# A change to a kernel

A Trainium2 kernel in raw Bass. Each change is traced through the code before it is run; then its result is given, and at the end why.

## The inputs

From the reference program:

~~~python
D_MODEL = 1024
BATCH = 1
SEQ = 512
DEPTH = 1
DEC_BATCH = 8
DEC_SEQ = 1
PAST_LEN = 1024
PAGE_SIZE = 128
HEAD_DIM = 64
HEADS_PER_GROUP = 4
ATTN_GROUPS = ((128, 1), (512, 4), (2048, 16))
N_GROUPS = 3
N_ATTN_HEADS = HEADS_PER_GROUP * N_GROUPS
ATTN_WIDTH = N_ATTN_HEADS * HEAD_DIM
ATTN_OUT_WIDTH = HEADS_PER_GROUP * HEAD_DIM
BAND_BLOCK = 128
CONV_WIDTH = D_MODEL // 2
CONV_K = 3
N_EXPERT_GROUPS = 4
EXPERTS_PER_GROUP = 8
N_EXPERTS = N_EXPERT_GROUPS * EXPERTS_PER_GROUP
TOP_K_IN_GROUP = 2
EXPERT_FF = D_MODEL // 4
IN_COLS = 3 * ATTN_WIDTH + 3 * CONV_WIDTH + 2 * D_MODEL
RMS_EPS = 1e-6
kernel_name = 'hybrid_dilated_shortconv_hmoe_step'
_drawn_inputs = setup_inputs
def setup_inputs(seed: int = 0) -> dict:
    key = jax.random.key(seed)
    ks = jax.random.split(key, 28)
    def nrm(k, shape, scale):
        return scale * jax.random.normal(k, shape, jnp.float32)
    def kv_shape(window):
        return (DEPTH, DEC_BATCH, min(window, PAST_LEN), 2, HEADS_PER_GROUP, HEAD_DIM)
    return {
        'x_prompt': nrm(ks[0], (BATCH, SEQ, D_MODEL), 1.0),
        'x_sample': nrm(ks[1], (DEC_BATCH, DEC_SEQ, D_MODEL), 1.0),
        'cache_kv_w128': nrm(ks[2], kv_shape(ATTN_GROUPS[0][0]), 1.0),
        'cache_kv_w512': nrm(ks[3], kv_shape(ATTN_GROUPS[1][0]), 1.0),
        'cache_kv_w2048': nrm(ks[4], kv_shape(ATTN_GROUPS[2][0]), 1.0),
        'cache_conv': nrm(ks[5], (DEPTH, DEC_BATCH, CONV_K - 1, CONV_WIDTH), 1.0),
        'c_prompt': nrm(ks[6], (BATCH, D_MODEL), 1.0),
        'c_sample': nrm(ks[7], (DEC_BATCH, D_MODEL), 1.0),
        'g_mix': 1.0 + nrm(ks[8], (DEPTH, D_MODEL), 0.02),
        'w_ada': nrm(ks[9], (DEPTH, D_MODEL, 6 * D_MODEL), 0.5 * D_MODEL ** -0.5),
        'b_ada': nrm(ks[10], (DEPTH, 6 * D_MODEL), 0.02),
        'w_in': nrm(ks[11], (DEPTH, D_MODEL, IN_COLS), D_MODEL ** -0.5),
        'conv_w': nrm(ks[12], (DEPTH, CONV_K, CONV_WIDTH), CONV_K ** -0.5),
        'w_pa': nrm(ks[13], (DEPTH, ATTN_OUT_WIDTH, D_MODEL), ATTN_OUT_WIDTH ** -0.5),
        'w_pb': nrm(ks[14], (DEPTH, CONV_WIDTH, D_MODEL), CONV_WIDTH ** -0.5),
        'w_o': nrm(ks[15], (DEPTH, D_MODEL, D_MODEL), D_MODEL ** -0.5),
        'g_ffn': 1.0 + nrm(ks[16], (DEPTH, D_MODEL), 0.02),
        'w_router_group': nrm(ks[17], (DEPTH, D_MODEL, N_EXPERT_GROUPS), D_MODEL ** -0.5),
        'b_router_group': nrm(ks[18], (DEPTH, N_EXPERT_GROUPS), 0.01),
        'w_router_expert': nrm(ks[19], (DEPTH, D_MODEL, N_EXPERTS), D_MODEL ** -0.5),
        'b_router_expert': nrm(ks[20], (DEPTH, N_EXPERTS), 0.01),
        'w_gate_e': nrm(ks[21], (DEPTH, N_EXPERTS, D_MODEL, EXPERT_FF), D_MODEL ** -0.5),
        'w_up_e': nrm(ks[22], (DEPTH, N_EXPERTS, D_MODEL, EXPERT_FF), D_MODEL ** -0.5),
        'w_down_e': nrm(ks[23], (DEPTH, N_EXPERTS, EXPERT_FF, D_MODEL), EXPERT_FF ** -0.5),
        'g_final': 1.0 + nrm(ks[24], (D_MODEL,), 0.02),
    }
def setup_inputs(seed=0):
    import zlib
    import numpy as np
    out = dict(_drawn_inputs(seed))
    spreads = {}
    factors = {'cache_kv_w128': 4.087,
     'cache_kv_w512': 2.921,
     'g_ffn': 4.638,
     'b_router_group': 8.0,
     'b_router_expert': 8.0,
     'g_final': 2.814}
    for name, (base, spread) in spreads.items():
        noise = np.random.default_rng([zlib.crc32(name.encode()), seed]).standard_normal(out[name].shape)
        drawn = base * np.exp(spread * noise) if base else spread * noise
        out[name] = __import__('jax').numpy.asarray(drawn.astype(out[name].dtype))
    for name, factor in factors.items():
        out[name] = (out[name] * factor).astype(out[name].dtype)
    return out
~~~

## The kernel

This version passes the check below. Parts that the changes do not touch are left out, as marked.

~~~python
from contextlib import ExitStack
import numpy as np
import concourse.bass as bass
from concourse import mybir
F32 = mybir.dt.float32
F32R = mybir.dt.float32r
I32 = mybir.dt.int32
U32 = mybir.dt.uint32
ALU = mybir.AluOpType
ACT = mybir.ActivationFunctionType
AX = mybir.AxisListType
P = 128
D = 1024
KD = D // P
TP = 512
TS = 8
T = TP + TS
NB = TP // P
HALF = T // 2
G, H, DH = 3, 4, 64
AW = G * H * DH
OW = H * DH
CW = D // 2
CF = CW // P
# ... lines 25 to 28 left out
NG, EG = 4, 8
NE = NG * EG
# ... lines 31 to 36 left out
R = 64
RBITS = R.bit_length() - 1
OVER = 2 * T // (R + 1)
NTILE = NE + OVER
# ... lines 41 to 51 left out
NCONV = NQKV + 3 * CF
NEARLY = NCONV + 3
TURNED = (2, 4, 5, 7, 2, 4, 5, 2)
WRING = 2
EUN = 4
# ... lines 57 to 62 stand in the diff
CHUNKS = (((0, 0, 0), (0, 1, 0), (0, 1, 1)), ((0, 2, 1), (0, 2, 2), (0, 3, 2), (0, 3, 3)),
          tuple((1, r, r) for r in range(4)), tuple((2, r, r) for r in range(4)))
# ... lines 65 to 77 left out
def hybrid_step(nc, x_prompt, x_sample, kv0, kv1, kv2, cache_conv, c_prompt, c_sample, g_mix, w_ada0, w_ada, b_ada, w_in,
# ... lines 79 to 81 left out
    with ctx:
        ctx.enter_context(nc.allow_non_contiguous_dma(reason="small vectors"))
        def sem(name):
            return ctx.enter_context(nc.semaphore(name))
# ... lines 86 to 91 left out
        with nc.sbuf_tensor("w_parts", [P, 2, 2, KD, P], F32R) as w_parts, \
                nc.sbuf_tensor("h_parts", [P, 2, KD, T], F32R) as h_parts:
            pass
        near = layout["X"]
        arena = ctx.enter_context(nc.sbuf_tensor("arena", [P, near], F32))
        arena_b = ctx.enter_context(nc.sbuf_tensor("arena_b", [P, at - near], F32))
        def region(name, off, n, rows=P):
            lo = layout[name] + off
            if lo < near:
                assert lo + n <= near
                return arena[0:rows, lo:lo + n]
            return arena_b[0:rows, lo - near:lo - near + n]
        def cube(ap, n):
            return ap.rearrange("p (a b) -> p a b", a=n)
# ... lines 106 to 133 left out
        g8 = region("CT", 0, P, KD)
# ... lines 135 to 142 left out
        crow = region("QK", 4 * D, D, 1 + TS)
        wo0_at = layout["VTOK"] + 5 * AW - 4 * D
# ... lines 145 to 173 left out
        qk_work = 2 * AT * T - 2928
        ys = cube(region("QK", 0, D), YB)
        hTe = cube(region("QK", qk_work + D, D), 2)
        silu = cube(region("QK", qk_work + 2 * D, 2 * P), 2)
        actv = cube(region("QK", qk_work + 2 * D + 2 * P, 2 * P), 2)
        actT = cube(region("QK", qk_work + 2 * D + 4 * P, 2 * P), 2)
        factor = cube(region("QK", 2 * D, D), 2)
# ... lines 181 to 189 stand in the diff
        def take(n, rows=P):
            small[0] += n
            assert small[0] <= 3984, small[0]
# ... lines 193 to 195 left out
        ccT = cube(take(CF * 19), CF)
        gmixT = take(KD)
# ... lines 198 to 205 left out
        ssq = take(8)
        rstd = take(8)
# ... lines 208 to 221 left out
        rbias = etake(NG + NE)
# ... lines 223 to 244 left out
        upper = region("M", 8 * D, P)
        ones = region("M", 8 * D + P, P)
        slot_i = region("M", 8 * D + 2 * P, P)
# ... lines 248 to 253 stand in the diff
            assert late[0] <= KD * T, late[0]
            return region("QK", late[0] - n, n)
        count = etake(NE)
        extra = etake(NE)
        extra_i = etake(NE).bitcast(I32)
        upto = etake(NE)
        before = etake(NE)
# ... lines 261 to 269 left out
        slot_col = cube(etake(6), 2)
        owner_f = etake(OVER)
        owner = etake(OVER).bitcast(I32)
        nover = etake(1).bitcast(I32)
        at_tile = ltake(5 * 2 * NE).rearrange("p (t k e) -> p t k e", t=5, k=2)
        ov_val = ltake(10 * 3 * OVER).rearrange("p (t k v o) -> p t k v o", t=5, k=2, v=3)
        lists = cube(ltake(2 * NTILE).bitcast(I32), 2)
        per_slot = cube(ltake(3 * NTILE), 3)
        ov_slot = oh_slot
        owner_c = region("M", 3 * D + 512, OVER * NE).rearrange("p (o e) -> p o e", o=OVER)
        ps = [ctx.enter_context(nc.psum_tensor(f"bank{i}", [P, 512], F32)) for i in range(8)]
        q_d = nc.dram_tensor("q_scratch", [TS, AW], F32).ap()
        mod_d = nc.dram_tensor("mod_scratch", [1 + TS, 6 * D], F32).ap()
        x_d = nc.dram_tensor("x_scratch", [TP, D], F32).ap()
# ... lines 284 to 289 stand in the diff
        s_ada = [sem(f"s_ada{i}") for i in range(4)]
# ... lines 291 to 298 left out
        s_eg = [sem(f"s_eg{i}") for i in range(SLOTS)]
# ... lines 300 to 308 stand in the diff
        s_mod = sem("s_mod")
        s_sq = sem("s_sq")
# ... lines 311 to 320 left out
        s_wr = sem("s_wr")
# ... lines 322 to 361 left out
        s_x2 = sem("s_x2")
        s_h2 = sem("s_h2")
        s_h2w = [sem(f"s_h2w{i}") for i in range(2)]
        s_h2T = sem("s_h2T")
# ... lines 366 to 372 stand in the diff
        s_pick = sem("s_pick")
# ... lines 374 to 380 left out
        s_hg = [sem(f"s_hg{i}") for i in range(EUN)]
# ... lines 382 to 385 left out
        s_gu = sem("s_gu")
# ... lines 387 to 390 left out
        s_y = sem("s_y")
        s_ye = sem("s_ye")
        s_sc = [sem(f"s_sc{i}") for i in range(EUN)]
# ... lines 394 to 396 left out
        s_moe = sem("s_moe")
# ... lines 398 to 404 stand in the diff
        s_res = sem("s_res")
# ... lines 406 to 440 left out
        plan.append(("turn_u", len(batches)))
# ... lines 442 to 447 stand in the diff
        p_kv = (p_kv128, p_kv512, p_kv2048)
# ... lines 449 to 451 left out
        yp_v = y_prompt[0].rearrange("(t p) d -> t p d", p=P)
# ... lines 453 to 458 stand in the diff
            return k + 2 if k < 4 else k + 3
        def at_least(eng, s, v):
            if not (isinstance(v, int) and v <= 0):
# ... lines 462 to 464 left out
        def _(sp):
# ... lines 466 to 483 left out
            for n in range(WRING, len(ORDER)):
# ... lines 485 to 496 left out
                if n == NCONV + 6:
                    sp.wait_ge(s_pv, NS)
# ... lines 499 to 510 stand in the diff
            sp.wait_ge(s_gfu, 1)
            def load_gate_up(e, slot, half):
                s1 = w_gate_up[e] if isinstance(e, int) else w_gate_up[bass.ds(e, 1)].rearrange("o j p n -> (o j) p n")
                signal = s_eg_last if isinstance(e, int) and e == NE - 1 and half else s_eg[slot]
                sp.dma_start(gu_at[slot][half], s1[half]).then_inc(signal, 16)
            def load_down(e, slot, part):
                s1 = w_down[e] if isinstance(e, int) else w_down[bass.ds(e, 1)].rearrange("o p n -> (o p) n")
# ... lines 518 to 526 left out
            def keep_x(n):
                i = RB[n]
                sp.wait_ge(s_x2, 2 * n + 2)
                if i == 4:
                    sp.dma_start(xs_d, x[0:TS, i]).then_inc(s_xw, 16)
                else:
                    sp.dma_start(x_d[i * P:i * P + P], x[:, i]).then_inc(s_xw, 16)
# ... lines 534 to 547 left out
            sp.wait_ge(s_sq, 15)
# ... lines 549 to 553 left out
            for e in range(SLOTS, NE):
                sp.wait_ge(s_gu, e - SLOTS + 1)
                for half in range(2):
                    load_gate_up(e, e % SLOTS, half)
                if e < DSLOTS:
                    continue
# ... lines 560 to 569 stand in the diff
                with sp.Fori(0, n_over) as o:
                    sp.wait_ge(s_y, o + NE)
                    e = sp.value_load(owner[0:1, bass.ds(o, 1)], min_val=0, max_val=NE - 1)
                    load_gate_up(e, 0, 0)
# ... lines 574 to 585 stand in the diff
            sp.wait_ge(s_res, 4)
            sp.dma_start(ys_v.rearrange("b (c d) -> (b c) d", c=16), tail_in[:, 0]).then_inc(s_out, 16)
            for c in range(2):
                half = slice(512 * c, 512 * (c + 1))
                sp.wait_ge(s_res, 5 + c)
                sp.dma_start(yp_v[3][:, half], res[:, 3, half]).then_inc(s_out, 16)
            sp.wait_ge(s_out, 16 * 6)
        @block.gpsimd
        def _(pool):
# ... lines 595 to 599 left out
            def link(ins):
                own[0] += 1
                ins.then_inc(s_pool, 1)
                pool.wait_ge(s_pool, own[0])
            pool.memset(minus_half, -0.5)
            link(pool.memset(ident, 1.0))
            link(pool.affine_select(out=ident, in_=ident, compare_op=ALU.is_equal, fill=0.0, base=0,
                                    pattern=[[-1, P]], channel_multiplier=1))
            pool.engine_nop().then_inc(s_ident, 1)
            link(pool.iota(nb0, pattern=[[1, 256]], base=-P, channel_multiplier=-1,
                           allow_small_or_imprecise_dtypes=True))
            link(pool.affine_select(out=nb0, in_=nb0, compare_op=ALU.is_ge, fill=-BIG, base=P,
                                    pattern=[[-1, 256]], channel_multiplier=1))
            link(pool.affine_select(out=nb0, in_=nb0, compare_op=ALU.is_ge, fill=-BIG, base=0,
                                    pattern=[[1, 256]], channel_multiplier=-1))
            pool.iota(delta_i, pattern=[[-1, P]], base=P, channel_multiplier=1).then_inc(s_bias, 1)
            link(pool.iota(nb1, pattern=[[DIL[1], P]], base=0, channel_multiplier=-DIL[1],
                           allow_small_or_imprecise_dtypes=True))
            pool.affine_select(out=nb1, in_=nb1, compare_op=ALU.is_ge, fill=-BIG, base=0, pattern=[[-1, P]],
                               channel_multiplier=1).then_inc(s_bias, 1)
# ... lines 620 to 632 left out
            for g in range(G):
# ... lines 634 to 642 left out
                else:
                    vals = p_kv[g][0, 0].rearrange("(i r) a h d -> i r a (h d)", r=DIL[1])[:, :, 1]
                    pool.dma_start(vals, vtok[:, 0:NB, mine]).then_inc(s_kv, 16)
# ... lines 646 to 654 left out
            for j in range(4):
                dst = mod_d.rearrange("r (g j n) -> j r g n", g=3, j=4)[j][:, 1:3]
# ... lines 657 to 662 left out
            for g in range(G):
                if g:
                    pool.wait_ge(s_kqp, g)
                pool.dma_start(qb.rearrange("p (b f) -> p b f", b=TS),
                               q_d[:, g * OW:(g + 1) * OW].rearrange("(o b) f -> o b f", o=1)
                               .to_broadcast([P, TS, OW])).then_inc(s_qr, 16)
            for h in range(H):
                for g in range(G):
                    pool.iota(biasS[:, h, g], pattern=[[DIL[g], P]], base=-DIL[g] * KEYS[g], channel_multiplier=0,
                              allow_small_or_imprecise_dtypes=True)
# ... lines 673 to 682 left out
            pool.wait_ge(s_pT, NS)
            pool.wait_ge(s_smo, 1)
# ... lines 685 to 690 stand in the diff
            pool.dma_start(s_conv[0, :, 1], ustate[2:2 + TS]).then_inc(s_ustw, 16)
            pool.wait_ge(s_ustw, 32)
            pool.wait_ge(s_smo, 1)
            f = dict(allow_small_or_imprecise_dtypes=True)
            pool.iota(iota_e, pattern=[[1, NTILE]], base=0, channel_multiplier=0, **f)
            pool.iota(iota_g.rearrange("p (i g) -> p i g", g=NG), pattern=[[0, EG], [1, NG]], base=0,
                      channel_multiplier=0, **f)
            pool.iota(slot_i.rearrange("p (j s) -> p j s", j=2), pattern=[[0, 2], [1, R]], base=0,
                      channel_multiplier=0, **f)
# ... lines 700 to 711 left out
            link(pool.affine_select(out=first_row, in_=first_row, compare_op=ALU.is_ge, fill=SKIP + 1.0, base=R - 1,
                                    pattern=[[0, 1]], channel_multiplier=-1))
            link(pool.affine_select(out=upper, in_=upper, compare_op=ALU.is_gt, fill=0.0, base=0,
                                    pattern=[[1, P]], channel_multiplier=-1))
            pool.engine_nop().then_inc(s_const, 1)
            for n, i in enumerate(RB):
                inverse_root(5 + n, i)
                pool.wait_ge(s_h2, 2 * n + 2)
                dst = h_d.rearrange("(t j) d -> t (j d)", j=2)[i * P:i * P + rows[i]]
                pool.dma_start(dst, h2t[0:rows[i], n % 2]).then_inc(s_h2w[n % 2], 16)
# ... lines 722 to 726 left out
            last_read, last_written = pool.to_reg(2 * T - 1), pool.to_reg(4 * T - 1)
# ... lines 728 to 731 left out
            def index_of(e, j, which, kept, s):
                if isinstance(e, int):
                    return lists[:, which, e:e + 1]
                pool.tensor_copy(kept[:, j:j + 1], lists[:, which, bass.ds(e, 1)]).then_inc(s, 1)
                apart(s, e - NE + 1)
                return kept[:, j:j + 1]
            def gather(e, j):
                apart(s_t, e - EUN + 1)
                ix = index_of(e, j, 0, gi, s_gx)
                pool.indirect_dma_start(out=hg[:, j], out_offset=None, in_=h_d,
                                        in_offset=bass.IndirectOffsetOnAxis(ap=ix, axis=0),
                                        bounds_check=last_read, oob_is_err=False).then_inc(s_hg[j], 16)
# ... lines 744 to 751 stand in the diff
            for e in range(NE):
                if e + EUN < NE:
                    gather(e + EUN, e % EUN)
                scatter(e, e % EUN)
                if e == 10:
                    link(pool.memset(own_rows, 1.0))
# ... lines 758 to 769 stand in the diff
                    scatter(o + NE, 0)
                    apart(s_sc[0], 16 * o + (16 * (NE // EUN) + 16))
                pool.engine_nop().then_inc(s_moe, 2)
            for n, i in enumerate((0, 1, 4, 2, 3)):
                pool.wait_ge(s_ms, 10 + n + 1)
                pool.tensor_tensor(rstd[:, i:i + 1], rstd[:, i:i + 1], minus_half, ALU.pow).then_inc(s_rstd, 1)
        logits = [ps[1][:, 448:484]] + [ps[0][:, 64 * n:64 * n + NG + NE] for n in range(1, 5)]
# ... lines 777 to 786 left out
        def _(act):
            act.dma_start(crow[0:1], c_prompt).then_inc(s_c, 16)
            act.dma_start(crow[1:1 + TS], c_sample).then_inc(s_c, 16)
            act.dma_start(ccrow[0:2 * TS], cache_conv[0].rearrange("b j c -> (b j) c")).then_inc(s_c, 16)
# ... lines 791 to 797 stand in the diff
                at = 12 * (j % 2)
                act.dma_start(ada_bias[32 * j:32 * j + 1 + TS, at:at + 4].rearrange("p s n -> p (s n)"),
                              b_v[0, j:j + 1].to_broadcast([1 + TS, 512])).then_inc(s_bada, 16)
            for i in range(5):
                act.wait_ge(s_x[i], 16)
                at_least(act, s_sq, i)
                act.activation(region("VTOK", 0, D, rows[i]),
                               x[0:rows[i], i], ACT.Square, accum_out=ssq[0:rows[i], i:i + 1]).then_inc(s_sq, 1)
# ... lines 806 to 810 left out
            def feature(n, s):
# ... lines 812 to 819 left out
                if kind in "vkq":
                    if kind == "v" and s == 0:
                        at_least(act, s_tokT, n - 1)
                    dst = {"v": vst[:, n % 2], "k": kT[:, f], "q": qT[:, f]}[kind]
                    act.activation(dst[:, span], src, ACT.Copy).then_inc(s_feat, 1)
# ... lines 825 to 828 left out
                elif kind in ("ga", "gb"):
# ... lines 830 to 834 left out
                    act.activation(dst[:, span], src, ACT.Sigmoid).then_inc(s_sig, 1)
# ... lines 836 to 894 left out
            for n, i in enumerate(RB):
# ... lines 896 to 898 left out
                for c, total in enumerate((ssq, mx)):
                    half = slice(512 * c, 512 * (c + 1))
                    act.wait_ge(s_x2, 2 * n + c + 1)
                    act.activation(h2t[0:r, n % 2, half], x[0:r, i, half], ACT.Square, scale=1.0 / 32.0,
                                   accum_out=total[0:r, i:i + 1]).then_inc(s_sq, 1)
# ... lines 904 to 911 left out
            def silu_of(e, j):
                b = j % 2
                act.wait_ge(s_gu, e + 1)
                at_least(act, s_am, e - 1)
                act.activation(silu[:, b], ps[2 + b][:, 0:P], ACT.Silu).then_inc(s_si, 1)
# ... lines 917 to 929 left out
            n_over = act.value_load(nover[0:1, 0:1], min_val=0, max_val=OVER)
            with act.If(n_over > 0):
                with act.Fori(0, n_over) as o:
# ... lines 933 to 949 stand in the diff
            own = [0]
            def link(ins):
                own[0] += 1
                ins.then_inc(s_dve, 1)
                dve.wait_ge(s_dve, own[0])
# ... lines 955 to 959 left out
                                     ).then_inc(s_bias, 1)
# ... lines 961 to 970 stand in the diff
                dve.tensor_scalar(rstd[0:r, i:i + 1], ssq[0:r, i:i + 1], 1.0 / D, EPS, ALU.mult, ALU.add).then_inc(s_ms, 1)
                dve.wait_ge(s_rstd, i + 1)
                dve.tensor_scalar(x[0:r, i], x[0:r, i], rstd[0:r, i:i + 1], None, ALU.mult).then_inc(s_xn, 1)
# ... lines 974 to 983 left out
            def first_out(j):
# ... lines 985 to 995 left out
                shift, scale = 32 * j, 64 + 32 * j
# ... lines 997 to 1017 left out
            def by_rows(n):
# ... lines 1019 to 1026 left out
                dve.tensor_copy(dst, sm[0:TS, 0:P]).then_inc(s_tok, 1)
# ... lines 1028 to 1060 left out
            for what, *a in plan:
# ... lines 1062 to 1135 left out
                elif what == "pv_s":
# ... lines 1137 to 1139 left out
                    dve.tensor_reduce(o_own, o_all.rearrange("p b d -> p d b"), AX.X, ALU.add).then_inc(s_self, 1)
                elif what == "join_s":
                    dve.wait_ge(s_join, 1)
                    dve.tensor_copy(attnT[:, :, TP:T], cube(ps[7][:, 0:2 * TS], 2)).then_inc(s_smo, 1)
# ... lines 1144 to 1165 left out
            def wide(ap, n):
                return ap.unsqueeze(len(ap.shape)).to_broadcast([*ap.shape, n])
            def choose(n):
                i = RB[n]
# ... lines 1170 to 1176 stand in the diff
                link(dve.max(g_top[0:r, i], lg[:, NE:NV]))
                link(dve.max_index(g_ix[0:r], g_top[0:r, i], lg[:, NE:NV]))
# ... lines 1179 to 1191 left out
            def place(n):
# ... lines 1193 to 1198 left out
                dve.tensor_tensor(oh_slot[0:r, i], slot_i[0:r].unsqueeze(1).to_broadcast([r, 2, P]),
                                  wide(rk[0:r, i], P), ALU.is_equal).then_inc(s_ohs, 1)
            for n, i in enumerate(RB):
# ... lines 1202 to 1209 left out
                for c in range(2):
# ... lines 1211 to 1221 left out
                    dve.tensor_tensor(x[0:r, i, half], x[0:r, i, half], h2[:, half], ALU.add).then_inc(s_x2, 1)
# ... lines 1223 to 1226 left out
                dve.wait_ge(s_sq, 5 + 2 * n + 2)
# ... lines 1228 to 1310 left out
            def factor_of(e, j, ix):
                b = j % 2
                dve.tensor_copy(slot_col[:, b], per_slot[:, :, ix].rearrange("p a o -> p (a o)")).then_inc(s_col, 1)
                dve.wait_ge(s_col, e + 1)
                dve.tensor_scalar(factor[:, b], gate_h, slot_col[:, b, 0:1], slot_col[:, b, 1:2], ALU.mult, ALU.add
                                  ).then_inc(s_fct, 1)
            def down_of(e, j, landed):
# ... lines 1318 to 1329 stand in the diff
            def overflow(e):
                if e == 0:
                    extra_tiles()
                elif e == 1:
                    extra_places()
                elif e == 2:
# ... lines 1336 to 1353 stand in the diff
                    act_of(o + NE, 0)
# ... lines 1355 to 1381 stand in the diff
                dve.tensor_tensor_reduce(y64[:, 1], tail_in[:, 0], tail_in[:, 0], 1.0, 0.0, ALU.mult, ALU.add,
                                         ssq64).then_inc(s_q64, 1)
            def samples_mean_square():
                dve.wait_ge(s_r64, 1)
                dve.tensor_scalar(rstd[:, 4:5], ps[4][:, 0:1], 1.0 / D, EPS, ALU.mult, ALU.add).then_inc(s_ms, 1)
            def samples_normed():
                dve.wait_ge(s_rstd, 10 + 3)
# ... lines 1389 to 1410 stand in the diff
            dve.tensor_scalar(rstd[:, 3:4], ssq[:, 3:4], mx[:, 3:4], EPS, ALU.add, ALU.add).then_inc(s_ms, 1)
            for c in range(2):
                normed(4, 3, slice(512 * c, 512 * (c + 1)))
# ... lines 1414 to 1427 stand in the diff
                if a == 4:
                    pe.wait_ge(s_feat, 4)
                elif a == 8:
                    pe.wait_ge(s_tok, 1)
                for k in (first, first + 1):
# ... lines 1433 to 1528 left out
            def to_rows(n):
# ... lines 1530 to 1537 left out
                pe.transpose(row_bank[n][1][0:TS, 0:P], src[:, TP:T], idn).then_inc(s_tokT, 1)
# ... lines 1539 to 1547 left out
            for what, *a in plan:
# ... lines 1549 to 1596 left out
                elif what in ("turn", "turn_u"):
# ... lines 1598 to 1604 left out
                    else:
                        pe.wait_ge(s_u, 2 * CF)
# ... lines 1607 to 1683 left out
            def ranks(n):
                pe.wait_ge(s_mem, max(n + 1, 2))
                pe.matmul(ranked[n], ones, past[:, n], start=True, stop=False, skip_group_check=True)
                pe.matmul(ranked[n], upper, member[:, RB[n]], start=False, stop=True, skip_group_check=True).then_inc(s_rank, 1)
            def pick(n):
# ... lines 1689 to 1691 left out
                for k in range(2):
                    ins = pe.matmul(ps[4][:, 0:2 * NE], oh_slot[0:r, i, k], oh_rows[0:r, i, k].rearrange("p v e -> p (v e)"),
# ... lines 1694 to 1700 stand in the diff
                    if k == KD - 1:
                        pe.wait_ge(s_mrg, KD)
# ... lines 1703 to 1728 left out
            pe.wait_ge(s_x2, 8)
# ... lines 1730 to 1744 left out
            def turn_rows(e, j, gathered):
                b = j % 2
                pe.wait_ge(s_hg[j % EUN], gathered)
# ... lines 1748 to 1761 left out
            def gate_up(e, j, slot, loaded):
# ... lines 1763 to 1766 left out
                gate_up_part(e, j, slot, 1).then_inc(s_gu, 1)
            def turn_act(e, j):
                pe.wait_ge(s_am, e + 1)
                at_least(pe, s_at, e)
                pe.transpose(ps[4][:, 0:P], actv[:, j % 2], idn).then_inc(s_ta, 1)
# ... lines 1772 to 1782 left out
            def down(e, j, slot, loaded):
                down_waits(e, slot, loaded)
                down_part(e, j, slot, 0)
                down_part(e, j, slot, 1).then_inc(s_y, 1)
            def finish(e):
                slot = e % DSLOTS
                down(e, e, slot, 16 * len(dn_at[slot]) * (e // DSLOTS + 1))
            def before_last():
# ... lines 1791 to 1799 left out
                gate_up_part(e, e, slot, 1).then_inc(s_gu, 1)
                down_part(was, was, old, 1).then_inc(s_y, 1)
                turn_act(e, e)
            turn_rows(0, 0, 16)
            for e in range(NE):
# ... lines 1805 to 1815 left out
                if e == 7:
                    pe.wait_ge(s_ov, 1)
                    for n, i in enumerate(RB):
                        r = rows[i]
                        for k in range(2):
                            ins = pe.matmul(ps[7][:, 128:128 + 3 * OVER], ov_slot[0:r, i, k],
# ... lines 1822 to 1837 stand in the diff
_OUTS = [(1, TP, D), (TS, 1, D), (1, 1, 128, 2, H, DH), (1, 1, 512, 2, H, DH), (1, 1, 512, 2, H, DH),
         (1, 1, 2, CW), (1, TS, 1, 2, H, DH), (1, TS, 1, 2, H, DH), (1, TS, 1, 2, H, DH), (1, TS, 2, CW)]
def laid_out(t):
# ... lines 1841 to 1852 left out
    first = t["w_ada"][0][:, 0:2 * D].reshape(4, 2, P, 2, 2, 512)
# ... lines 1854 to 1881 left out
~~~

## The check

Each version is built for the chip and then run in the instruction-level simulator with its race detector on. The run must end, and the outputs must be finite and agree with the reference within bounds. A version can fail by a data race, a semaphore race, a deadlock, NaN or inf, wrong values, a read of memory that it has not written, or a refusal by the build. The simulator fills memory that was never written with NaN and refuses most reads of bytes that still belong to an earlier tile.

## Change 1, to the kernel above

~~~diff
--- before.py
+++ after.py
@@ -57,6 +57,7 @@
 SLOTS = 6
 DSLOTS = 7
 YB = 2
+LATE = 2
 SHEETS = [(h, s) for h in range(H) for s in range(4)]
 PAIRS = [(4 * h + s, 4 * h + 4 + s) for h in range(0, H, 2) for s in range(4)]
 NPAIR = len(PAIRS)
@@ -181,9 +182,14 @@
         y_at = 8 * D
         own_rows = region("M", y_at, P)
         tail_in = cube(region("M", y_at + P, 3 * DH), 3)
-        y64 = cube(region("M", y_at + P + 3 * DH, 2 * DH), 2)
+        y64 = cube(region("QK", 3 * D, 4 * DH), 4)
         ssq64 = region("M", y_at + P + 5 * DH, 1)
-        yk = region("SPLIT", 0, 8 * D).rearrange("p (t k d) -> p t k d", t=4, k=2)
+        xt = cube(region("SPLIT", 16 * D, 4 * D), 4)
+        yk = [cube(arena[:, wo0_at + 2 * D * i:wo0_at + 2 * D * (i + 1)], 2) for i in range(2)]
+        yk += [cube(region("M", 4 * D * i, 2 * D), 2) for i in range(2)]
+        y_over = [cube(region("SPLIT", 4 * D, 4 * D), 4), cube(region("X", 0, 4 * D), 4)]
+        ys_over = region("X", 4 * D, D // 2)
+        zeros = region("X", 2 * T, D // 2)
         gfin_b = region("M", 7 * D, D)
         res = cube(region("SPLIT", 11 * D, 5 * D), 5)
         small = [0]
@@ -248,6 +254,12 @@
         free_at = layout["CACHE"] + 5 * D - 200
         assert free_at >= layout["SPLIT"] + 23 * D and free_at + 10 * P <= wo0_at
         oh_slot = arena[:, free_at:free_at + 10 * P].rearrange("p (t k s) -> p t k s", t=5, k=2)
+        token_of = cube(arena[:, free_at:free_at + LATE * TP], LATE)
+        late_at = free_at + 10 * P
+        assert LATE * TP <= 10 * P and late_at + P + 2 * LATE <= wo0_at
+        iota_t = arena[:, late_at:late_at + P]
+        tok_i = arena[:, late_at + P:late_at + P + LATE].bitcast(I32)
+        tok_f = arena[:, late_at + P + LATE:late_at + P + 2 * LATE]
         late = [3 * D]
         def ltake(n):
             late[0] += n
@@ -284,6 +296,7 @@
         xs_d = nc.dram_tensor("xs_scratch", [TS, D], F32).ap()
         h_d = nc.dram_tensor("h_scratch", [2 * T, D // 2], F32).ap()
         y_d = nc.dram_tensor("y_scratch", [4 * T, D // 2], F32).ap()
+        yl_d = nc.dram_tensor("y_late_scratch", [4 * T, D // 2], F32).ap()
         s_x = [sem(f"s_xin{i}") for i in range(5)]
         s_c = sem("s_c")
         s_bz = sem("s_bz")
@@ -300,9 +313,7 @@
         s_eg_last = sem("s_eg_last")
         s_ed = [sem(f"s_ed{i}") for i in range(DSLOTS)]
         s_ident = sem("s_ident")
-        s_csilu = sem("s_csilu")
-        s_cT = sem("s_cT")
-        s_cvec = sem("s_cvec")
+        s_cond = sem("s_cond")
         s_adamm = sem("s_adamm")
         s_adaev = sem("s_adaev")
         s_modT = sem("s_modT")
@@ -366,7 +377,6 @@
         s_h2c = sem("s_h2c")
         s_rt = sem("s_rt")
         s_const = sem("s_const")
-        s_rb = sem("s_rb")
         s_mem = sem("s_mem")
         s_rank = sem("s_rank")
         s_ohs = sem("s_ohs")
@@ -398,7 +408,8 @@
         s_t64 = sem("s_t64")
         s_q64 = sem("s_q64")
         s_r64 = sem("s_r64")
-        s_yfirst = sem("s_yfirst")
+        s_yz = sem("s_yz")
+        s_late = sem("s_late")
         s_xw = sem("s_xw")
         s_xl = sem("s_xl")
         s_yk = [sem(f"s_yk{i}") for i in range(5)]
@@ -442,6 +453,7 @@
         batches.append(("u",))
         more_halves(99, NEARLY)
         QB, PT, PV = (2, 3, 4, 5), (5, 6, 2), (3, 4)
+        LATE_BANK = ((0, 1), (2, 3), (4, 7), (5, 6))
         RB = [(4 if i == 0 else i - 1) for i in range(5)]
         rows = [P, P, P, P, TS]
         kv = (kv0, kv1, kv2)
@@ -453,6 +465,7 @@
         xs_v = x_sample.rearrange("b o d -> (b o) d")
         ys_v = y_sample.rearrange("b o d -> (b o) d")
         y4 = y_d.rearrange("(t k j) d -> t k (j d)", k=2, j=2)
+        yl4 = yl_d.rearrange("(t k j) d -> t k (j d)", k=2, j=2)
         tile_bank = [(ps[3], ps[7]) if n == 1 else (ps[0], ps[1]) for n in range(len(ORDER))]
         row_bank = [(ps[2 + 2 * (n % 2)], ps[3 + 2 * (n % 2)] if n else ps[6]) for n in range(NQKV)]
         def h_done(k):
@@ -499,12 +512,13 @@
                     sp.wait_ge(s_ustw, 32)
                     sp.dma_start(wo[0].rearrange("p k n -> p (k n)"), w_o[0]).then_inc(s_wo, 16)
                     sp.dma_start(wrt.rearrange("p k n -> p (k n)"), w_router).then_inc(s_wr, 16)
-                    sp.dma_start(rbias, b_router.to_broadcast([P, NG + NE])).then_inc(s_rb, 16)
+                    sp.dma_start(rbias, b_router.to_broadcast([P, NG + NE])).then_inc(s_wr, 16)
             for part in range(2):
                 sp.wait_ge(s_half, 2 * (len(ORDER) - 1 + part))
                 mine = slice(2 * D * part, 2 * D * (part + 1))
                 sp.dma_start(wo[1].rearrange("p k n -> p (k n)")[:, mine], w_o[1][:, mine]).then_inc(s_wo1[part], 16)
             sp.wait_ge(s_proj, KD)
+            sp.wait_ge(s_yz, 48)
             for i in RB:
                 sp.dma_start(x[0:rows[i], i], xp_v[i] if i < 4 else xs_v).then_inc(s_x[i], 16)
             sp.wait_ge(s_mrg, KD)
@@ -560,10 +574,15 @@
                 sp.wait_ge(s_y, e - DSLOTS + 1)
                 for part in range(len(dn_at[e % DSLOTS])):
                     load_down(e, e % DSLOTS, part)
-            sp.wait_ge(s_y, NE - 2)
+            sp.wait_ge(s_gu, NE - 5)
             for i in range(4):
-                sp.dma_start(x[:, i], x_d[i * P:i * P + P]).then_inc(s_xl, 16)
+                sp.dma_start(xt[:, i], x_d[i * P:i * P + P]).then_inc(s_xl, 16)
+            sp.wait_ge(s_y, NE - 4)
             sp.dma_start(gfin_b, g_final.rearrange("(o d) -> o d", o=1).to_broadcast([P, D])).then_inc(s_xl, 16)
+            for j in range(EUN):
+                sp.wait_ge(s_sc[j], 16 * len(range(j, NE - LATE, EUN)))
+            for i in range(4):
+                sp.dma_start(yk[i], y4[i * P:(i + 1) * P]).then_inc(s_yk[i], 16)
             sp.wait_ge(s_over, 1)
             n_over = sp.value_load(nover[0:1, 0:1], min_val=0, max_val=OVER)
             with sp.If(n_over > 0):
@@ -574,12 +593,14 @@
                     load_gate_up(e, 0, 1)
                     load_down(e, 0, 0)
                 sp.wait_ge(s_moe, 1)
+                for k in range(2):
+                    sp.dma_start(y_over[k], yl4[0:TP, k].rearrange("(t p) d -> p t d", p=P)).then_inc(s_yz, 16)
             for j in range(EUN):
                 sp.wait_ge(s_sc[j], 16 * (NE // EUN))
-            sp.dma_start(yk[:, 0, 0], y4[0:P, 0]).then_inc(s_yfirst, 16)
-            sp.dma_start(yk[:, 0, 1], y4[0:P, 1]).then_inc(s_yk[0], 16)
-            for i in range(1, 4):
-                sp.dma_start(yk[:, i], y4[i * P:(i + 1) * P]).then_inc(s_yk[i], 16)
+            for q, rows_d in enumerate((y4, yl4)):
+                for kk in range(2):
+                    sp.dma_start(y64[:, 2 * q + kk], rows_d[TP:T, kk].rearrange("b (c d) -> b c d", c=16)
+                                 ).then_inc(s_yk[4], 16)
             for i in range(3):
                 sp.wait_ge(s_res, i + 1)
                 sp.dma_start(yp_v[i], res[:, i]).then_inc(s_out, 16)
@@ -685,6 +706,15 @@
             md = mod_d[:, 2 * D:6 * D].rearrange("r (v d) -> r v d", v=4)
             pool.dma_start(mod_p, md[0:1].to_broadcast([P, 4, D])).then_inc(s_modr, 16)
             pool.dma_start(mod_s, md[1:1 + TS]).then_inc(s_modr, 16)
+            link(pool.memset(zeros, 0.0))
+            def clear(rows_d, lo, n):
+                per = n // P if n >= P else 1
+                dst = rows_d[lo:lo + n].rearrange("(p r) d -> p r d", r=per)
+                pool.dma_start(dst, zeros[0:n // per].unsqueeze(1).to_broadcast([n // per, per, D // 2])
+                               ).then_inc(s_yz, 16)
+            clear(y_d, 0, 4 * TP)
+            clear(y_d, 4 * TP, 4 * TS)
+            clear(yl_d, 4 * TP, 4 * TS)
             pool.wait_ge(s_cp, len(batches))
             pool.dma_start(gffn_b, g_ffn.to_broadcast([P, D])).then_inc(s_modr, 16)
             pool.dma_start(p_conv[0, 0], ustate[0:2]).then_inc(s_ustw, 16)
@@ -744,8 +774,9 @@
             def scatter(e, j):
                 ix = index_of(e, j, 1, si, s_sx)
                 apart(s_ye, e + 1)
-                pool.indirect_dma_start(out=y_d, out_offset=bass.IndirectOffsetOnAxis(ap=ix, axis=0),
-                                        in_=ys[:, j % YB], in_offset=None, bounds_check=last_written, oob_is_err=False
+                late = not isinstance(e, int) or e >= NE - LATE
+                pool.indirect_dma_start(out=yl_d if late else y_d, out_offset=bass.IndirectOffsetOnAxis(ap=ix, axis=0),
+                                        in_=ys_over if late and not isinstance(e, int) else ys[:, j % YB], in_offset=None, bounds_check=last_written, oob_is_err=False
                                         ).then_inc(s_sc[j], 16)
             for e in range(EUN):
                 gather(e, e)
@@ -758,12 +789,17 @@
                     for base, sign in ((0, 1), (TS * 2 - 1, -1)):
                         link(pool.affine_select(out=own_rows, in_=own_rows, compare_op=ALU.is_ge, fill=0.0, base=base,
                                                 pattern=[[-16 * sign, TS], [0, 16]], channel_multiplier=sign))
+                    link(pool.iota(iota_t, pattern=[[1, P]], base=0, channel_multiplier=0,
+                                   allow_small_or_imprecise_dtypes=True))
                     pool.engine_nop().then_inc(s_const, 1)
             pool.wait_ge(s_over, 1)
             n_over = pool.value_load(nover[0:1, 0:1], min_val=0, max_val=OVER)
             with pool.If(n_over > 0):
                 for j in range(EUN):
                     pool.wait_ge(s_sc[j], 16 * (NE // EUN))
+                link(pool.memset(zeros, 0.0))
+                clear(yl_d, 0, 4 * TP)
+                pool.wait_ge(s_yz, 64)
                 with pool.Fori(0, n_over) as o:
                     apart(s_ye, o + NE)
                     gather(o + NE, 0)
@@ -791,7 +827,7 @@
             act.dma_start(ccrow[2 * TS:2 * TS + 3], conv_w[0]).then_inc(s_c, 16)
             act.dma_start(g8, g_mix.rearrange("o (k p) -> (o k) p", p=P)).then_inc(s_c, 16)
             act.wait_ge(s_c, 16 * 5)
-            act.activation(crow, crow, ACT.Silu).then_inc(s_csilu, 1)
+            act.activation(crow, crow, ACT.Silu).then_inc(s_cond, 1)
             act.wait_ge(s_bz, 1)
             b_v = b_ada[0].rearrange("(g j n) -> g j n", g=3, j=4)
             for j in range(4):
@@ -933,17 +969,13 @@
                     expert(o + NE, 0)
                     silu_of(o + NE, 0)
                 act.wait_ge(s_moe, 1)
-            for j in range(EUN):
-                act.wait_ge(s_sc[j], 16 * (NE // EUN))
-            for kk in range(2):
-                act.dma_start(y64[:, kk], y4[TP:T, kk].rearrange("b (c d) -> b c d", c=16)).then_inc(s_yk[4], 16)
             for i in range(3):
                 act.wait_ge(s_x2, 10 + i + 1)
-                act.activation(res[:, i], x[:, i], ACT.Square, scale=1.0 / 32.0, accum_out=ssq[:, i:i + 1]).then_inc(s_sq, 1)
+                act.activation(res[:, i], xt[:, i], ACT.Square, scale=1.0 / 32.0, accum_out=ssq[:, i:i + 1]).then_inc(s_sq, 1)
             for c, total in enumerate((ssq, mx)):
                 half = slice(512 * c, 512 * (c + 1))
                 act.wait_ge(s_x2, 14 + c)
-                act.activation(res[:, 3, half], x[:, 3, half], ACT.Square, scale=1.0 / 32.0,
+                act.activation(res[:, 3, half], xt[:, 3, half], ACT.Square, scale=1.0 / 32.0,
                                accum_out=total[:, 3:4]).then_inc(s_sq, 1)
         @block.vector
         def _(dve):
@@ -961,10 +993,10 @@
             dve.wait_ge(s_ident, 1)
             quarter = ident.rearrange("p (j k r) -> p j k r", j=2, k=2)
             dve.tensor_tensor(both_quarters.rearrange("p (j r) -> p j r", j=2), quarter[:, :, 0], quarter[:, :, 1], ALU.add)
-            dve.wait_ge(s_cT, 1)
+            dve.wait_ge(s_cond, 2)
             dve.tensor_copy(cvec[:, :, 0:1 + TS], cube(ps[2][:, 0:KD * 32], KD)[:, :, 0:1 + TS])
             dve.tensor_copy(ccT, cube(ps[3][:, 0:CF * 32], CF)[:, :, 0:19])
-            dve.tensor_copy(gmixT, ps[3][:, CF * 32:CF * 32 + KD]).then_inc(s_cvec, 1)
+            dve.tensor_copy(gmixT, ps[3][:, CF * 32:CF * 32 + KD]).then_inc(s_cond, 1)
             for i in range(5):
                 r = rows[i]
                 dve.wait_ge(s_sq, i + 1)
@@ -1170,7 +1202,7 @@
                 r = rows[i]
                 if n == 0:
                     dve.wait_ge(s_const, 1)
-                    dve.wait_ge(s_rb, 16)
+                    dve.wait_ge(s_wr, 32)
                 dve.wait_ge(s_rt, n + 1)
                 lg = lgt[0:r, i]
                 link(dve.tensor_tensor(lg[:, 0:NG + NE], logits[n][0:r], rbias[0:r], ALU.add))
@@ -1318,12 +1350,14 @@
                 b = j % 2
                 dve.wait_ge(s_fct, e + 1)
                 dve.wait_ge(s_y, e + 1)
+                out = ys[:, j % YB]
                 if isinstance(e, int):
                     if e >= YB:
                         dve.wait_ge(s_sc[(e - YB) % EUN], 16 * ((e - YB) // EUN + 1))
                 else:
                     dve.wait_ge(s_sc[0], landed)
-                dve.scalar_tensor_tensor(out=ys[:, j % YB], in0=ps[5 + b][:], scalar=slot_col[:, b, 2:3], in1=factor[:, b],
+                    out = ys_over
+                dve.scalar_tensor_tensor(out=out, in0=ps[5 + b][:], scalar=slot_col[:, b, 2:3], in1=factor[:, b],
                                          op0=ALU.mult, op1=ALU.mult).then_inc(s_ye, 1)
             def column(e):
                 return slice(e, e + 1) if isinstance(e, int) else bass.ds(e, 1)
@@ -1336,18 +1370,29 @@
                     extra_rows()
                 elif e == 7:
                     extra_lists()
+                elif e == 14:
+                    late_tokens()
+            def late_tokens():
+                dve.wait_ge(s_const, 2)
+                link(dve.tensor_scalar(tok_i, lists[:, 1, NE - LATE:NE], 2, None, ALU.arith_shift_right))
+                link(dve.tensor_copy(tok_f, tok_i))
+                for n in range(LATE):
+                    for b in range(NB):
+                        dve.tensor_scalar(token_of[:, n, b * P:(b + 1) * P], iota_t, float(b * P), tok_f[:, n:n + 1],
+                                          ALU.add, ALU.is_equal)
             for e in range(NE):
                 act_of(e, e)
                 if e == 0:
                     dve.wait_ge(s_wsl, 1)
                     link(dve.tensor_copy(per_slot[:, 2, 0:NE], ps[5][:, 0:NE]))
-                else:
+                elif e < NE - 1:
                     down_of(e - 1, (e - 1) % EUN, 16 * ((e - 1) // EUN))
                 act_turned(e, e)
                 factor_of(e, e, column(e))
                 overflow(e)
+            down_of(NE - 2, (NE - 2) % EUN, 16 * ((NE - 2) // EUN))
+            n_over = dve.value_load(nover[0:1, 0:1], min_val=0, max_val=OVER)
             down_of(NE - 1, (NE - 1) % EUN, 16 * ((NE - 1) // EUN))
-            n_over = dve.value_load(nover[0:1, 0:1], min_val=0, max_val=OVER)
             with dve.If(n_over > 0):
                 dve.wait_ge(s_sc[2], 16 * (NE // EUN))
                 with dve.Fori(0, n_over) as o:
@@ -1355,27 +1400,33 @@
                     act_turned(o + NE, 0)
                     factor_of(o + NE, 0, column(o + NE))
                     down_of(o + NE, 0, 16 * o + 16 * (NE // EUN))
+                dve.wait_ge(s_xl, 16 * 5)
+                dve.wait_ge(s_yz, 16 * 6)
+                for k in range(2):
+                    link(dve.tensor_tensor(xt, xt, y_over[k], ALU.add))
             def first(i):
-                if i:
-                    dve.wait_ge(s_yk[i], 16)
-                else:
+                if i == 0:
                     dve.wait_ge(s_xl, 16 * 5)
-                    dve.wait_ge(s_yfirst, 16)
-                link(dve.tensor_tensor(x[:, i], x[:, i], yk[:, i, 0], ALU.add))
+                dve.wait_ge(s_yk[i], 16)
+                link(dve.tensor_tensor(xt[:, i], xt[:, i], yk[i][:, 0], ALU.add))
             def second(i):
-                if i == 0:
-                    dve.wait_ge(s_yk[0], 16)
-                dve.tensor_tensor(x[:, i], x[:, i], yk[:, i, 1], ALU.add).then_inc(s_x2, 1)
+                dve.wait_ge(s_late, i + 1)
+                for c in range(2):
+                    half = slice(512 * c, 512 * (c + 1))
+                    ins = dve.tensor_tensor(xt[:, i, half], xt[:, i, half], ps[LATE_BANK[i][c]][:], ALU.add)
+                    if c or i == 3:
+                        ins.then_inc(s_x2, 1)
             def mean_square(n, i):
                 dve.wait_ge(s_sq, 15 + i + 1)
                 dve.tensor_scalar(rstd[:, i:i + 1], ssq[:, i:i + 1], EPS, None, ALU.add).then_inc(s_ms, 1)
             def normed(n, i, c=slice(0, D)):
                 dve.wait_ge(s_rstd, 10 + n + 1)
-                dve.scalar_tensor_tensor(out=res[:, i, c], in0=x[:, i, c], scalar=rstd[:, i:i + 1], in1=gfin_b[:, c],
+                dve.scalar_tensor_tensor(out=res[:, i, c], in0=xt[:, i, c], scalar=rstd[:, i:i + 1], in1=gfin_b[:, c],
                                          op0=ALU.mult, op1=ALU.mult).then_inc(s_res, 1)
             def samples_summed():
                 dve.wait_ge(s_t64, 48)
-                dve.wait_ge(s_yk[4], 32)
+                dve.wait_ge(s_yk[4], 64)
+                link(dve.tensor_tensor(y64[:, 0:2], y64[:, 0:2], y64[:, 2:4], ALU.add))
                 link(dve.tensor_tensor(y64[:, 0], y64[:, 0], y64[:, 1], ALU.add))
                 link(dve.tensor_tensor(y64[:, 0], y64[:, 0], tail_in[:, 1], ALU.mult))
                 link(dve.tensor_tensor(tail_in[:, 0], tail_in[:, 0], y64[:, 0], ALU.add))
@@ -1389,22 +1440,20 @@
                 dve.scalar_tensor_tensor(out=tail_in[:, 0], in0=tail_in[:, 0], scalar=rstd[:, 4:5], in1=tail_in[:, 2],
                                          op0=ALU.mult, op1=ALU.mult).then_inc(s_res, 1)
             first(0)
+            first(1)
             second(0)
-            first(1)
+            first(2)
             mean_square(0, 0)
             second(1)
             normed(0, 0)
-            first(2)
+            first(3)
             mean_square(1, 1)
             second(2)
             normed(1, 1)
             samples_summed()
-            first(3)
             samples_mean_square()
             mean_square(3, 2)
-            for c in range(2):
-                half = slice(512 * c, 512 * (c + 1))
-                dve.tensor_tensor(x[:, 3, half], x[:, 3, half], yk[:, 3, 1, half], ALU.add).then_inc(s_x2, 1)
+            second(3)
             normed(3, 2)
             samples_normed()
             dve.wait_ge(s_sq, 20)
@@ -1414,14 +1463,14 @@
         @block.tensor
         def _(pe):
             pe.wait_ge(s_ident, 1)
-            pe.wait_ge(s_csilu, 1)
+            pe.wait_ge(s_cond, 1)
             idn = ident
             for k in range(KD):
                 pe.transpose(ps[2][:, 32 * k:32 * k + 1 + TS], crow[:, k * P:(k + 1) * P], idn[0:1 + TS, 0:1 + TS])
             for f in range(CF):
                 pe.transpose(ps[3][:, 32 * f:32 * f + 19], ccrow[:, f * P:(f + 1) * P], idn[0:19, 0:19])
-            pe.transpose(ps[3][:, 32 * CF:32 * CF + KD], g8, idn[0:KD, 0:KD]).then_inc(s_cT, 1)
-            pe.wait_ge(s_cvec, 1)
+            pe.transpose(ps[3][:, 32 * CF:32 * CF + KD], g8, idn[0:KD, 0:KD]).then_inc(s_cond, 1)
+            pe.wait_ge(s_cond, 3)
             def ada_step(a):
                 pe.wait_ge(s_ada[3], 32 * (a - 3) + 16)
                 g, first = a // 4, 2 * (a % 4)
@@ -1694,7 +1743,7 @@
                                     start=(n == 0 and k == 0), stop=(n == 4 and k == 1), skip_group_check=True)
                 if n == 4:
                     ins.then_inc(s_pick, 1)
-            pe.wait_ge(s_wr, 16)
+            pe.wait_ge(s_wr, 32)
             def project_samples():
                 pe.wait_ge(s_cp, len(batches))
                 for k in range(KD):
@@ -1822,16 +1871,37 @@
                                             ov_val[0:r, i, k].rearrange("p v o -> p (v o)"),
                                             start=(n == 0 and k == 0), stop=(n == 4 and k == 1), skip_group_check=True)
                     ins.then_inc(s_ovl, 1)
-            finish(NE - 1)
             pe.wait_ge(s_over, 1)
             used0, down0 = len(range(0, NE, SLOTS)), len(range(0, NE, DSLOTS))
             n_over = pe.value_load(nover[0:1, 0:1], min_val=0, max_val=OVER)
+            finish(NE - 1)
             with pe.If(n_over > 0):
                 with pe.Fori(0, n_over) as o:
                     turn_rows(o + NE, 0, 16 * o + (16 * (NE // EUN) + 16))
                     gate_up(o + NE, 0, 0, 32 * o + (32 * used0 + 32))
                     turn_act(o + NE, 0)
                     down(o + NE, 0, 0, 16 * o + (16 * down0 + 16))
+            def late_rows(n, i, first):
+                e = NE - LATE + n
+                pe.wait_ge(s_ye, e + 1)
+                for c in range(2):
+                    slots = slice(R * c, R * c + R)
+                    ins = pe.matmul(ps[LATE_BANK[i][c]][:], token_of[slots, n, i * P:(i + 1) * P], ys[slots, e % YB],
+                                    start=first, stop=True, skip_group_check=True)
+                return ins
+            def second_rows(i):
+                pe.wait_ge(s_yk[i], 16)
+                for c in range(2):
+                    ins = pe.matmul(ps[LATE_BANK[i][c]][:], idn, yk[i][:, 1, 512 * c:512 * c + 512], start=False,
+                                    stop=True, skip_group_check=True)
+                return ins
+            late_rows(0, 0, True)
+            second_rows(0)
+            late_rows(1, 0, False).then_inc(s_late, 1)
+            for i in range(1, NB):
+                late_rows(0, i, True)
+                late_rows(1, i, False)
+                second_rows(i).then_inc(s_late, 1)
             pe.wait_ge(s_const, 2)
             pe.wait_ge(s_q64, 1)
             pe.matmul(ps[4][:, 0:1], own_rows, ssq64, start=True, stop=True).then_inc(s_r64, 1)
~~~

### Trace

1. Hunks in order.
- Constants: `LATE = 2`.
- Buffers: `y64` moves to QK 3D with four planes. `xt` is SPLIT 16D..20D. `yk` becomes four pieces (two at `wo0_at`, two at M 0 and M 4D). `y_over`, `ys_over` and `zeros` are added.
- More buffers: `token_of` lies over `oh_slot`. `iota_t`, `tok_i` and `tok_f` lie after it.
- DRAM: `yl_d`.
- Semaphores: `s_cond` replaces three, `s_rb` folds into `s_wr`, `s_yfirst` goes, and `s_yz` and `s_late` come. `LATE_BANK` names all eight banks.
- sp: earlier loads of `xt`, `gfin_b` and `yk`, plus the `y64` loads.
- pool: clears, split scatter, `iota_t`, overflow clear.
- act: loses the `y64` loads and squares `xt`.
- dve: `late_tokens`, new tail order, PSUM adds.
- pe: `late_rows` and `second_rows`.

2. `s_cond`. ACT Silu raises it to 1. PE waits 1 and its last transpose raises it to 2. DVE waits 2 and its third copy raises it to 3. PE waits 3. Each increment is gated by the previous value, so no wait can be met by another increment.

3. `s_wr`. Two DMAs of 16 are in flight together. Could a 16 be mixed from both? Both printed waits are now 32, the full sum, so the mix is harmless.

4. Clears. `clear(y_d, 0, 2048)`: per = 16, destination [128,16,512], source `zeros` broadcast to the same shape. `clear(.., 2048, 32)`: per = 1, 32 partitions. The rows are distinct and end at 4T = 2080. The memset is linked before the DMAs. Three times 16 gives 48, and sp waits 48 before it reloads `x` over `zeros`. Scatters depend on experts, which depend on that `x`, so zeros land first. Pool waits nothing that sp owes it between the clears and that wait, except through work that precedes `s_proj`. What else lives at X+2T at that moment is in omitted lines.

5. Which rows of the scratch tensors are read? Experts 0..29 write `y_d`. Experts 30, 31 and overflow tiles write `yl_d`. A prompt row absent from `y_d` is now zero, not unwritten. `yl_d` prompt rows are read only inside `If(n_over > 0)`, after `clear(yl_d, 0, 4 * TP)` and the wait for 64. Sample rows of both tensors are cleared and then added. The overflow clear comes after all `s_sc` counts, so it erases the late scatters, whose prompt part comes through PE instead; nothing is counted twice. The printed increments of `s_yz` sum to 64 + 32 = 96, the figure in DVE's `16 * 6`.

6. sp waits for `yk`: `len(range(j,30,4))` is 8, 8, 7, 7 for j = 0..3. Could scatter 30 fill `s_sc[2]` to 112 before scatter 26 has landed? `down_of(28)` waits `s_sc[2] >= 112`, and scatter 30 waits `s_ye >= 31`, which is later. Likewise `down_of(29)` guards `s_sc[3]` ahead of scatter 31. Overflow scatters add to `s_sc[0]` only after pool has waited for 128. No mix is possible.

7. Weight slots under the new destinations. `s_gu >= 27` leaves gate/up slots 3,4,5,0,1 live and frees slot 2. `s_y >= 28` leaves down slots 0,1,2,3 live and frees 4,5,6. After scatter 29, down slots 2 and 3 and gate/up slot 1 may be live. `gu_at` and `dn_at` are in omitted lines, so whether `xt`, `gfin_b` and `yk` lie in dead slots cannot be shown; each threshold does match the last user of one slot.

8. `y64` at QK 3D overlaps the start of the `ltake` area, where `at_tile` (320 words) is the first printed piece. `lists` and `per_slot` come later, past 800 words, so the 256 words miss them. The overflow tables are built by e = 7 and `y64` is filled after all scatters. It closes for the printed pieces.

9. `token_of` over `oh_slot`. The last PE read of `ov_slot` is at e = 7 and signals `s_ovl`; DVE writes at e = 14, after waits on `s_y` for later experts, which PE raises after those matmuls. `iota_t` comes at pool e = 10 before the second `s_const` increment. Pool reaches it after `s_ye >= 11`, which DVE gives in trip 11, so the wait at 14 cannot lock. `tok_i` and `tok_f` are linked before use. `tensor_scalar` computes (iota + 128b) == token, exact in fp32 below 2^24.

10. Meaning of `token_of`. The scatter row is 4t + 2k + j, so shift by 2 gives t. `last_written` bounds valid rows at 2079; a skipped slot must exceed it, hence token at least 520, never in 0..511. Samples give 512..519, no match. Partitions 64c..64c+63 carry half c, as `y4` with `(j d)` expects, and `late_rows` sends them to bank c. The values agree.

11. Does an empty slot bring NaN, now that PE contracts over all 64 slots? Zero times NaN would be NaN, whereas the old scatter skipped such rows. PE already transposed all of `hg[:, j]` in the earlier version, which passed, so the bytes are likely written fp32 leftovers. The intermediate matmuls keep slots apart and DVE multiplies by the slot weight. Finite leftovers close it; what exactly lies in `hg` before is in omitted lines. This remains a risk.

12. PE tail. `late_rows(0, 0, True)` waits `s_ye >= 31` and starts banks 0 and 1 with K = 64 fp32 operands on matching partitions. `second_rows(0)` adds with K = 128, then expert 31 adds after `s_ye >= 32`. For i = 1..3 the first matmul starts the bank and the others accumulate. 512 fp32 columns fill one bank. Before i = 3, with no overflow tiles, DVE reads of banks 5 and 6 are complete by `s_ye >= 32`. Banks 2, 3 and 4 were consumed before down(31). For bank 4 the last DVE copy precedes down(31), and the overflow matmul into bank 7 was at e = 7. Matmuls complete in program order, as the Trainium skill's page "TensorE: Matmul & The Clock Gate" states, so one increment on c = 1 covers both banks.

13. Bank 4 is written again by the `own_rows` matmul with `start=True`. Is tile 2 read first? PE waits `s_q64`, raised in `samples_summed()`, which follows `second(2)` on strict-FIFO VectorE. Safe. `samples_mean_square` then reads after `s_r64`.

14. DVE tail. `first(i)` is linked, then `second(i)` takes one PSUM input and one SBUF input, which is legal. `s_x2` goes 11, 12, 13 for i = 0..2 and 14, 15 for i = 3, matching ACT's waits `10 + i + 1` and `14 + c`. `s_ms` order is 0, 1, samples, 2, 3, matching pool. `normed` reads `xt` after the `s_rstd` chain. `s_yk[4]` receives 4 × 16 = 64.

15. Cycles at the end. sp issues `yk` before it waits on `s_over`; `s_over` comes from DVE's early overflow steps, so PE's earlier `pe.wait_ge(s_over, 1)` holds nothing up. `s_late` needs `s_ye` 32 and `s_yk`, neither of which needs `s_late`. `ys` planes 0 and 1 are not rewritten afterwards, since the overflow writes `ys_over`.

16. Weighing. No printed line yields a fault. Unseen placements (slots under `xt` and `yk`, X+2T, the 132 words before `wo0_at`) are the residual risk, a race first and a NaN through empty slots second. The riskiest new access is the bank 4 reuse, closed by `pe.wait_ge(s_q64, 1)`. The forecast is a pass.

Verdict before the run: it passes the check (chance of passing: 75 in 100).

### Result

The version deadlocked.

~~~text
DeadlockException: Deadlock detected!
simulate(): machine quiescent with 24 timeline(s) still parked — deadlock:
  core 0 I-1683: parked on SemWait { wait: SyncWait { sync_type: semaphore, id: 194, ant_name: Some("s_x2"), wait_mode: sem_ge_imm, wait_value: Some(11), wait_reg: None }, receive_overhead_ns: 8 }
  core 0 I-3061: parked on SemWait { wait: SyncWait { sync_type: semaphore, id: 250, ant_name: Some("s_dve"), wait_mode: sem_ge_imm, wait_value: Some(195), wait_reg: None }, receive_overhead_ns: 11 }
  core 0 I-465: parked on SemWait { wait: SyncWait { sync_type: semaphore, id: 248, ant_name: Some("s_res"), wait_mode: sem_ge_imm, wait_value: Some(1), wait_reg: None }, receive_overhead_ns: 0 }
  core 0 I-7863: parked on SemWait { wait: SyncWait { sync_type: semaphore, id: 237, ant_name: Some("s_q64"), wait_mode: sem_ge_imm, wait_value: Some(1), wait_reg: None }, receive_overhead_ns: 29 }
[cut]
~~~

## Trying a fix

The message, cut after four entries, parks I-3061 on `s_dve` >= 195, I-1683 on `s_x2` >= 11, I-465 on `s_res` >= 1 and I-7863 on `s_q64` >= 1. The last three wait for the DVE tail. `link` adds to `own[0]` while the kernel is built, but its increment happens only when the instruction runs. Change 1 put `link(dve.tensor_tensor(xt, xt, y_over[k], ALU.add))` twice inside `dve.If(n_over > 0)`. With `n_over` 0 both are skipped, `s_dve` stays two behind, and the first link afterwards, in `first(0)`, can never be met. A repair can order the two adds without touching the shared count. A semaphore waited on only inside the branch does that on both paths. Pool's conditional `link` has no printed link after it, so it is harmless.

~~~diff
--- before.py
+++ after.py
@@ -411,4 +411,5 @@
         s_yz = sem("s_yz")
         s_late = sem("s_late")
+        s_yadd = sem("s_yadd")
         s_xw = sem("s_xw")
         s_xl = sem("s_xl")
@@ -1404,5 +1405,6 @@
                 dve.wait_ge(s_yz, 16 * 6)
                 for k in range(2):
-                    link(dve.tensor_tensor(xt, xt, y_over[k], ALU.add))
+                    dve.tensor_tensor(xt, xt, y_over[k], ALU.add).then_inc(s_yadd, 1)
+                    dve.wait_ge(s_yadd, k + 1)
             def first(i):
                 if i == 0:
~~~

With the branch skipped, `own[0]` and `s_dve` agree again, so `first(0)` goes on and releases `s_x2`, `s_res` and `s_q64`. With it taken, `s_yadd` reaches 1 and 2, ordering both adds and the later read of `xt`. One semaphore more still leaves fewer than before change 1, which dropped five and added three. What the deadlock hid remains the risk: NaN from empty slots in `late_rows`, or a placement in left-out lines. A pass is likelier than not. Chance of passing: 80 in 100.

The patched version passed the check.

The run confirms that the parked waits are gone and that the tail's values agree with the reference on the simulator; the patched version was not run on a chip. The failing run must have skipped the overflow branch, so no run is shown to have exercised the two waits on `s_yadd`, which rest on the code. The patch cures the fault, adds no order beyond what `link` intended, and gives up no part of the change.

## Why change 1 failed

The rule comes from the printed `link`: a total that Python counts at build time holds as a wait only if every counted increment also runs, on either side of a runtime branch. Before the change, no printed line inside `dve.If(n_over > 0)` called `link`, so no printed line made the DVE count differ between the two paths; the bodies of `act_of` and `act_turned` are left out. A chip would hang too on such an input: the wait can never be met, and the Trainium skill's page "Debugging Trainium Hangs" lists unsatisfiable semaphore waits as a cause.

The trace in hindsight. Step 14 went wrong. It says "`first(i)` is linked" and checks `s_x2`, `s_ms` and `s_yk[4]`, but never counts `s_dve`. It assumed that a linked call after the `If` needs only its own increment. Step 5 examined the overflow block for clears and `s_yz` only, and step 15 looked for cycles, while this wait lacks increments on its own engine.

The printed `own[0] += 1` and `dve.wait_ge(s_dve, own[0])`, with two calls under `dve.If(n_over > 0)` and more after it, show the shortfall before any run. Step 16's "No printed line yields a fault" is therefore false.

Pool also has a linked memset inside its `If`, but no printed Pool line after that block calls `link`; the patched version keeps it.

To carry over. When a linked instruction moves into a runtime `If`, compare the Python-side counter with the semaphore on the skipped path, and check every later wait that uses that counter.
